# A change to a kernel

A Trainium2 kernel in Tile. Each change is traced through the code before it is run; then its result is given, and at the end why.

## The inputs

From the reference program:

~~~python
D_MODEL = 1024
BATCH = 1
SEQ = 512
DEPTH = 2
DEC_BATCH = 8
DEC_SEQ = 4
PAST_LEN = 1024
PAGE_SIZE = 128
N_HEADS_RET = 4
HD_RET = 128
D_RET = N_HEADS_RET * HD_RET
N_HEADS_ATT = 8
HD_ATT = 64
D_ATT = N_HEADS_ATT * HD_ATT
D_MIX = D_RET + D_ATT
D_IN = 4 * D_RET + 3 * D_ATT
SPLITS = (D_RET, 2 * D_RET, 3 * D_RET, 4 * D_RET, 4 * D_RET + D_ATT, 4 * D_RET + 2 * D_ATT)
DIL_PATTERNS = ((128, 1), (512, 4), (2048, 16))
WIN_MAX = 2048
RET_CHUNK = 128
D_FF = 2816
CONV_W = 3
ROPE_THETA = 10000.0
EPS = 1e-6
kernel_name = "hybrid_retention_dilated_attn_convffn_step"
_drawn_inputs = setup_inputs
def setup_inputs(seed: int = 0) -> dict:
    key = jax.random.key(seed)
    ks = jax.random.split(key, 20)
    f32 = jnp.float32
    nrm = lambda k, shape, scale: scale * jax.random.normal(k, shape, f32)
    w_ctx = min(WIN_MAX, PAST_LEN)
    return {
        "x_prompt": nrm(ks[0], (BATCH, SEQ, D_MODEL), 1.0),
        "x_sample": nrm(ks[1], (DEC_BATCH, DEC_SEQ, D_MODEL), 1.0),
        "cache_win_k": nrm(ks[2], (DEPTH, DEC_BATCH, w_ctx, N_HEADS_ATT, HD_ATT), 1.0),
        "cache_win_v": nrm(ks[3], (DEPTH, DEC_BATCH, w_ctx, N_HEADS_ATT, HD_ATT), 1.0),
        "state_ret": nrm(ks[4], (DEPTH, DEC_BATCH, N_HEADS_RET, HD_RET, HD_RET), 0.5),
        "state_conv": nrm(ks[5], (DEPTH, DEC_BATCH, CONV_W - 1, 2 * D_FF), 0.5),
        "norm1_w": 1.0 + nrm(ks[6], (DEPTH, D_MODEL), 0.02),
        "w_in": nrm(ks[7], (DEPTH, D_MODEL, D_IN), D_MODEL ** -0.5),
        "ret_gn_w": 1.0 + nrm(ks[8], (DEPTH, D_RET), 0.02),
        "w_out": nrm(ks[9], (DEPTH, D_MIX, D_MODEL), D_MIX ** -0.5),
        "norm2_w": 1.0 + nrm(ks[10], (DEPTH, D_MODEL), 0.02),
        "w_up": nrm(ks[11], (DEPTH, D_MODEL, 2 * D_FF), D_MODEL ** -0.5),
        "conv_w": nrm(ks[12], (DEPTH, CONV_W, 2 * D_FF), CONV_W ** -0.5),
        "conv_b": nrm(ks[13], (DEPTH, 2 * D_FF), 0.02),
        "w_down": nrm(ks[14], (DEPTH, D_FF, D_MODEL), D_FF ** -0.5),
        "final_norm_w": 1.0 + nrm(ks[15], (D_MODEL,), 0.02),
    }
def setup_inputs(seed=0):
    import zlib
    import numpy as np
    out = dict(_drawn_inputs(seed))
    spreads = {}
    factors = {'ret_gn_w': 4.656, 'final_norm_w': 8.177, 'conv_b': 4.267}
    for name, (base, spread) in spreads.items():
        noise = np.random.default_rng([zlib.crc32(name.encode()), seed]).standard_normal(out[name].shape)
        drawn = base * np.exp(spread * noise) if base else spread * noise
        out[name] = __import__('jax').numpy.asarray(drawn.astype(out[name].dtype))
    for name, factor in factors.items():
        out[name] = (out[name] * factor).astype(out[name].dtype)
    return out
~~~

## The kernel

This version passes the check below. Parts that the changes do not touch are left out, as marked.

~~~python
from contextlib import ExitStack
import numpy as np
import concourse.bass as bass
import concourse.tile as tile
from concourse import mybir
from concourse._compat import with_exitstack
F32 = mybir.dt.float32
F32R = mybir.dt.float32r
AF = mybir.ActivationFunctionType
OP = mybir.AluOpType
PSUM = bass.MemoryType.PSUM
DEPTH, D, SEQ, NB, T = 2, 1024, 512, 8, 4
PAST = 1024
NT = SEQ + NB * T
HC = NT // 2
PC = SEQ // 2
SC = NB * T // 2
KB = D // 128
ZB = 28
FB = 22
GROUPS = ((0, 5), (5, 10), (10, 14), (14, 18), (18, 22))
# ... lines 22 to 27 stand in the diff
_at = 0
for _n, _w in (("ident", 128), ("pbias", 512), ("sbias", 640), ("nbias", 256), ("dmask", 512), ("qdec", 512),
               ("kdec", 4), ("dmask_s", 128), ("kdec_s", 4), ("qdec_s", 16), ("own", 8)):
    CONST[_n] = (_at, _w)
# ... lines 32 to 34 left out
NPAR = 400
class Stream:
    def __init__(self, share):
        self.t = 0.0
# ... lines 39 to 69 stand in the diff
          consts_d, rope_d, y_o, kv_o, pret_o, sret_o, conv_o):
    nc = tc.nc
    pe, act, dve, pool, sp = nc.tensor, nc.scalar, nc.vector, nc.gpsimd, nc.sync
    cpool = ctx.enter_context(tc.tile_pool(name="consts", bufs=1))
    wpool = ctx.enter_context(tc.tile_pool(name="weights", bufs=1))
    work = ctx.enter_context(tc.tile_pool(name="work", bufs=1))
    psum = ctx.enter_context(tc.tile_pool(name="psum", bufs=1, space=PSUM))
    ctx.enter_context(tc.manual_schedule())
    st = Stream(0.7)
    uid = [0]
    def name(s):
# ... lines 81 to 87 stand in the diff
        return work.tile(shape, F32, name=name(s), tag=s, bufs=bufs)
    main = []
    halves = []
    def add_block(src, nk, rhs, evac, pre=None, hook=None):
        i = len(main)
        parts = [(0, nk)] if nk <= 4 else [(0, (nk + 1) // 2), ((nk + 1) // 2, nk)]
        main.append(dict(src=src, nk=nk, rhs=rhs, evac=evac, pre=pre, hook=hook, first=len(halves), parts=parts))
        for a, b in parts:
            halves.append((i, a, b))
    raw, split = {}, {}
    def load_w(i):
        if i < len(main):
            nk = main[i]["nk"]
            raw[i] = wpool.tile([128, nk, 128], F32, name=name("raw"), tag="raw", bufs=4)
            sp.dma_start(raw[i], main[i]["src"])
    def split_w(s):
        if s < len(halves):
            i, a, b = halves[s]
            hi = wpool.tile([128, b - a, 128], F32R, name=name("wh"), tag="wh", bufs=5)
            lo = wpool.tile([128, b - a, 128], F32R, name=name("wl"), tag="wl", bufs=5)
            act.activation(hi, raw[i][:, a:b, :], AF.Copy)
            dve.tensor_sub(lo, raw[i][:, a:b, :], hi.bitcast(F32))
            split[s] = (hi, lo)
    x = [cpool.tile([128, 2, HC], F32, name=f"x{n}") for n in range(KB)]
    par = cpool.tile([128, NPAR], F32, name="par")
    ones = cpool.tile([128, 128], F32, name="ones")
    eps = cpool.tile([128, 1], F32, name="eps")
    cst = cpool.tile([128, NCONST], F32, name="cst")
    C = {n: cst[:, a:a + w] for n, (a, w) in CONST.items()}
    ident = C["ident"]
    def load_consts():
        sp.dma_start(cst, consts_d)
    class Norm:
# ... lines 121 to 124 left out
        def feed(self, n, split_too=True):
            if split_too:
# ... lines 127 to 129 left out
                act.activation(h, x[n], AF.Copy, scale=w)
                dve.scalar_tensor_tensor(l, x[n], w, h.bitcast(F32), op0=OP.mult, op1=OP.subtract)
                self.h.append(h)
                self.l.append(l)
# ... lines 134 to 140 left out
        def finish(self):
            ps = psum.tile([128, 2, 512], F32, name=name("ps"), tag="main", bufs=2)
            for c in range(2):
                pe.matmul(ps[:, c, :HC], lhsT=ones, rhs=self.acc[:, c, :], start=True, stop=True)
            src = ps[:, :, :HC]
# ... lines 146 to 151 stand in the diff
            dve.tensor_mul(t, r, r)
            dve.tensor_mul(t, t, v)
            dve.scalar_tensor_tensor(r, t, 1.5, r, op0=OP.add, op1=OP.mult)
            self.rstd = r
            self.acc = None
    norms = [[Norm(0), Norm(2)], [Norm(1), Norm(3)], [Norm(4)]]
    def rhs_of(norm):
        return lambda k: (norm.h[k], norm.l[k])
    def two(ap, w):
        return ap.rearrange("p (c n) -> p c n", c=2)
    def scaled_out(ps, rstd, dst):
        dve.tensor_mul(two(dst[:, 0:SEQ], PC), ps[:, :, 0:PC], rstd[:, :, 0:PC])
        dve.tensor_mul(two(dst[:, SEQ:NT], SC), ps[:, :, PC:HC], rstd[:, :, PC:HC])
    def rotary_out(ps, cos, sin, half, dst):
        a = blk([128, 2, HC], F32, "ra")
        b = blk([128, 2, HC], F32, "rb")
        dve.tensor_mul(a, ps[:, :, :HC], cos)
        for q in range(0, 128, 2 * half):
            lo, hi = slice(q, q + half), slice(q + half, q + 2 * half)
            dve.tensor_mul(b[lo], ps[hi, :, :HC], sin[hi])
# ... lines 172 to 183 stand in the diff
    class Layer:
        pass
    def rope_tables(L, l, first):
        def load():
            tabs = []
            for j in (first, first + 1):
                t = blk([128, 2, HC], F32, "rope")
                sp.dma_start(t, rope_d[:, j])
                tabs.append(t)
            L.tab[first] = tabs
        return load
    def fold_tables(L, first, norm):
        for t in L.tab[first]:
            pool.tensor_mul(t, t, norm.rstd)
    def att_pair(L, l, hp):
        q, k, v = L.qa[hp], L.ka[hp], L.va[hp]
        ps = sec([128, 4, 128])
        for c in range(4):
            pe.transpose(ps[:, c, :], v[:, c * 128:(c + 1) * 128], ident)
        vt = blk([128, 4, 128], F32, "vt")
        act.activation(vt, ps, AF.Copy)
        yield 0.44, 1.5
        ps = sec([32, 128])
        pe.transpose(ps, v[:, SEQ:NT], ident)
        act.activation(L.vs[:, hp * 128:(hp + 1) * 128], ps, AF.Copy)
        L.va[hp] = None
        yield 0.11, 0.5
        po = None
# ... lines 212 to 231 stand in the diff
                    pe.transpose(ps[:, j, :], pr[s][:, j * 128:(j + 1) * 128], ident)
                pt = blk([128, 4, 128], F32, "pt")
                act.activation(pt[:, :i + 1, :], ps[:, :i + 1, :], AF.Copy)
                pts[s] = pt
                yield (i + 1) * 0.11, (1.5 if s else 0.0)
            if po is None:
                po = sec([128, 512])
            for j in range(i + 1):
                for s in range(2):
                    pe.matmul(po[64 * s:64 * s + 64, i * 128:(i + 1) * 128], lhsT=vt[:, j, 64 * s:64 * s + 64],
                              rhs=pts[s][:, j, :], start=j == 0, stop=j == i)
# ... lines 243 to 249 stand in the diff
        for hp in range(4):
            r = slice(32 * hp, 32 * hp + 32)
            pe.matmul(pa[r, :], lhsT=L.qpad[:, hp, b, :], rhs=kt[hp], start=True, stop=True,
                      tile_position=(0, 32 * hp))
        for hp in range(4):
            r = slice(32 * hp, 32 * hp + 32)
            pe.matmul(pb[r, 0:128], lhsT=L.qpad[:, hp, b, :], rhs=kt[4][:, hp * 128:(hp + 1) * 128],
                      start=True, stop=True, tile_position=(0, 32 * hp))
        for hp in range(4):
# ... lines 259 to 264 stand in the diff
        dve.tensor_tensor_reduce(p[:, 512:640], pb[:, :128], C["sbias"][:, 512:], -0.125, 3e38, OP.add, OP.min,
                                 m[:, 1:2])
        dve.tensor_tensor_reduce(p[:, 640:], pb[:, 128:], C["nbias"][:, b * 32:(b + 1) * 32], -0.125, 3e38, OP.add,
# ... lines 268 to 276 stand in the diff
        t1 = blk([128, 4, 128], F32, "pts")
        act.activation(t1, ps, AF.Copy)
        yield 0.44, 0.0
        ps = sec([128, 2, 128])
        pe.transpose(ps[:, 0, :], p[:, 512:640], ident)
        pe.transpose(ps[:32, 1, :], p[:, 640:672], ident)
# ... lines 283 to 289 stand in the diff
            for hp in range(4):
                r = slice(32 * hp, 32 * hp + 32)
                c = slice(hp * 128, hp * 128 + 128)
                if j < 4:
                    lhsT, rhs = t1[:, j, r], vt[j][:, c]
                elif j == 4:
                    lhsT, rhs = t2[:, 0, r], vt[4][:, c]
                else:
                    lhsT, rhs = t2[:32, 1, r], L.vs[:, c]
# ... lines 299 to 322 stand in the diff
            L.vt[b].append(t)
    def split_cat(L, k):
        h = blk([128, 2, HC], F32R, "ch")
        lo = blk([128, 2, HC], F32R, "cl")
        act.activation(h, L.cat[k], AF.Copy)
        dve.tensor_sub(lo, L.cat[k], h.bitcast(F32))
        L.cath[k] = (h, lo)
        L.cat[k] = None
    def ret_head(L, l, h):
        q, k, v = L.qr[h], L.kr[h], L.vr[h]
        ps = sec([128, 4, 128])
# ... lines 334 to 336 left out
        act.activation(kd, ps, AF.Copy, scale=C["kdec"][:, h:h + 1])
        qd = blk([128, 4, 128], F32, "qd")
        pool.tensor_mul(qd, q[:, :SEQ].rearrange("p (c i) -> p c i", c=4),
                        C["qdec"][:, None, h * 128:(h + 1) * 128].to_broadcast([128, 4, 128]))
        yield 0.44, 0.0
        ps = sec([128, 4, 128])
        for c in range(4):
            pe.transpose(ps[:, c, :], v[:, c * 128:(c + 1) * 128], ident)
        vt = blk([128, 4, 128], F32, "rv")
        act.activation(vt, ps, AF.Copy)
        yield 0.44, 0.0
        ps = sec([128, 4, 128])
# ... lines 349 to 352 left out
        dve.tensor_mul(sm, ps, C["dmask"][:, None, h * 128:(h + 1) * 128].to_broadcast([128, 4, 128]))
        yield 0.86, 0.0
        ps = sec([32, 4, 128])
# ... lines 356 to 358 left out
        act.activation(L.kds[:, h, :], ps[:, 0, :], AF.Copy, scale=C["kdec_s"][:32, h:h + 1])
        act.activation(L.vss[:, h, :], ps[:, 1, :], AF.Copy)
        dve.tensor_mul(L.sts[:, h, :], ps[:, 2, :32], C["dmask_s"][:32, h * 32:(h + 1) * 32])
        for b in range(NB):
            pool.tensor_mul(L.qdp[:, h, b, b * T:(b + 1) * T], q[:, SEQ + b * T:SEQ + (b + 1) * T],
                            C["qdec_s"][:, h * T:(h + 1) * T])
        yield 0.4, 0.5
        ps = sec([128, 4, 128])
        for c in range(4):
            pe.matmul(ps[:, c, :], lhsT=kd[:, c, :], rhs=vt[:, c, :], start=True, stop=True)
        ss = blk([128, 4, 128], F32, "ss")
# ... lines 370 to 376 stand in the diff
            pe.matmul(po[:, c, :], lhsT=sm[:, c, :], rhs=vt[:, c, :], start=True, stop=c == 0)
            if c:
                pe.matmul(po[:, c, :], lhsT=qd[:, c, :], rhs=ss[:, c - 1, :], start=False, stop=True)
        bst = small([128, 4, 6], "bst", 2)
        mv = small([128, 4, 2], "mv", 2)
        for c in range(4):
            dve.bn_stats(bst[:, c, :], po[:, c, :])
# ... lines 384 to 395 stand in the diff
        gw = par[:, P_GN + l * 4 + h:P_GN + l * 4 + h + 1]
        dve.scalar_tensor_tensor(L.cat[h][:, :, 0:PC], ps.rearrange("p (c a) n -> p c (a n)", c=2), gw,
                                 L.sg[h][:, :, 0:PC], op0=OP.mult, op1=OP.mult)
        yield 0.44, 0.0
    def ret_sample(L, l):
        po = sec([128, 128])
        for b in range(NB):
            for h in range(4):
                pe.matmul(po[32 * h:32 * h + 32, :], lhsT=L.qdp[:, h, b, :], rhs=L.s0[h][b // 4][:, b % 4, :],
                          start=b == 0, stop=False, tile_position=(0, 32 * h))
        for h in range(4):
            pe.matmul(po[32 * h:32 * h + 32, :], lhsT=L.sts[:, h, :], rhs=L.vss[:, h, :], start=False, stop=True,
                      tile_position=(0, 32 * h))
        bst = small([128, 6], "bst", 2)
        mv = small([128, 2], "mv", 2)
# ... lines 411 to 420 stand in the diff
            gw = par[:, P_GN + l * 4 + h:P_GN + l * 4 + h + 1]
# ... lines 422 to 440 stand in the diff
        L.tab = {}
        L.qa, L.ka, L.va = [None] * 4, [None] * 4, [None] * 4
        L.qr, L.kr, L.vr, L.sg = [None] * 4, [None] * 4, [None] * 4, [None] * 4
# ... lines 444 to 449 stand in the diff
            pool.memset(L.qpad, 0.0)
# ... lines 451 to 456 stand in the diff
            L.kds = small([32, 4, 128], "kds", 1)
            L.vss = small([32, 4, 128], "vss", 1)
            L.sts = small([32, 4, 32], "sts", 1)
        def va(hp):
            def evac(ps):
                if hp == 0:
# ... lines 463 to 476 stand in the diff
                L.qa[hp] = blk([128, NT], F32, "qa")
                rotary_out(ps, *L.tab[2], 32, L.qa[hp])
                for s in range(2):
                    r = slice(64 * s, 64 * s + 64)
# ... lines 481 to 508 stand in the diff
                L.vr[h] = blk([128, NT], F32, "vr")
                scaled_out(ps, norm.rstd, L.vr[h])
            return evac
        def kr(h):
            def evac(ps):
                L.kr[h] = blk([128, NT], F32, "kr")
                rotary_out(ps, *L.tab[0], 64, L.kr[h])
            return evac
        def qr(h):
            def evac(ps):
# ... lines 519 to 525 stand in the diff
        rhs = rhs_of(norm)
        order = []
        for hp in range(4):
            order += [(24 + hp, va(hp)), (20 + hp, ka(hp)), (16 + hp, qa(hp))]
        for h in range(4):
            order.append((12 + h, g(h)))
        for h in range(4):
            order += [(8 + h, vr(h)), (4 + h, kr(h)), (h, qr(h))]
        for n, (zb, evac) in enumerate(order):
            add_block(w_in[l, zb], KB, rhs, evac, pre=begin if n == 0 else None,
                      hook=norm.finish if n == 0 else None)
        def pre_att():
            norm.h, norm.l = [], []
            st.drain(f"att{l}")
            for k in range(4, 8):
                split_cat(L, k)
            for h in range(4):
                L.s0[h] = []
                for g in range(2):
# ... lines 545 to 566 stand in the diff
        def add_att(n):
            return lambda ps: dve.tensor_add(x[n], x[n], ps[:, :, :HC])
        def add_ret(n):
            def evac(ps):
# ... lines 571 to 577 left out
            add_block(w_out[l, n, :, 0:4, :], 4, lambda k: L.cath[k], add_ret(n), pre=pre_ret if n == 0 else None)
    def ffn(l):
        norm, nxt = norms[l][1], norms[l + 1][0]
        F = Layer()
        F.y = {}
        rhs = rhs_of(norm)
        def begin():
# ... lines 585 to 591 stand in the diff
            pool.tensor_copy(us[:, :, 0:2], F.ctx[:, blkno])
            dve.tensor_mul(two(u[:, 2:514], PC), ps[:, :, 0:PC], norm.rstd[:, :, 0:PC])
# ... lines 594 to 629 stand in the diff
                dve.tensor_add(x[n], x[n], ps[:, :, :HC])
                if last:
                    nxt.feed(n, l + 1 < DEPTH)
            return evac
        def add_up(gi):
            for j in range(*GROUPS[gi]):
                add_block(w_up[l, j], KB, rhs, up_g(j), pre=begin if j == 0 else None,
                          hook=norm.finish if j == 0 else None)
                add_block(w_up[l, FB + j], KB, rhs, up_v(j))
        def add_down(gi):
# ... lines 640 to 645 stand in the diff
                add_block(w_down[l, n, :, a:b, :], b - a, lambda k, a=a: F.y[a + k], down(n, last),
                          pre=free if n == 0 and gi else None)
        add_up(0)
        for gi in range(1, len(GROUPS)):
# ... lines 650 to 652 left out
    for l in range(DEPTH):
        mixer(l)
        ffn(l)
    sp.dma_start(par, params_d)
    dve.memset(ones, 1.0)
    dve.memset(eps, EPS)
    sp.dma_start(x[0], xin[:, 0])
    sp.dma_start(x[1], xin[:, 1])
    load_w(0)
    for n in range(2, KB):
        sp.dma_start(x[n], xin[:, n])
    load_w(1)
    load_w(2)
    load_consts()
    norms[0][0].feed(0)
    split_w(0)
    for n in range(1, 4):
        norms[0][0].feed(n)
    split_w(1)
    for n in range(4, KB):
        norms[0][0].feed(n)
    split_w(2)
    for i, b in enumerate(main):
        load_w(i + 3)
        if b["pre"]:
            b["pre"]()
        nk = b["nk"]
        ps = psum.tile([128, 2, 512], F32, name=name("ps"), tag="main", bufs=2)
        for pi, (a, e) in enumerate(b["parts"]):
            s = b["first"] + pi
            split_w(s + 3)
            wh, wl = split.pop(s)
            for k in range(a, e):
                xh, xl = b["rhs"](k)
                for w, r, first, last in ((wh, xh, k == 0, False), (wh, xl, False, False),
                                          (wl, xh, False, k == nk - 1)):
                    for c in range(2):
                        pe.matmul(ps[:, c, :HC], lhsT=w[:, k - a, :], rhs=r[:, c, :], start=first, stop=last)
                if b["hook"] and k == 5:
                    b["hook"]()
                st.main(0.7)
        raw.pop(i)
        b["evac"](ps)
    st.drain("")
    fin = norms[DEPTH][0]
    fin.finish()
    for n in range(KB):
        o = blk([128, 2, HC], F32, "yo")
        w = par[:, P_NORM + 32 + n:P_NORM + 33 + n]
        dve.scalar_tensor_tensor(o, x[n], w, fin.rstd, op0=OP.mult, op1=OP.mult)
        sp.dma_start(y_o[:, n], o)
def _tables():
# ... lines 705 to 707 left out
    def put(n, a):
        o, w = CONST[n]
        out[:a.shape[0], o:o + w] = a.reshape(a.shape[0], w)
# ... lines 711 to 725 left out
    nb = np.zeros((128, NB, NB * T), int)
    for b in range(NB):
        for tt in range(T):
            dd = t[:, 0] - tt
            nb[:, b, b * T + tt] = np.where(dd < 0, 0, 1 + 2 * (dd == 0))
    put("nbias", bias(nb))
    scale = f(128 ** -0.5)
    diff = (j - i).astype(f)
    dm = np.stack([np.where(diff >= 0, np.exp(np.maximum(diff, 0) * lg[h]), 0) * scale for h in range(4)], axis=1)
# ... lines 735 to 737 left out
    put("kdec", (np.exp((f(127) - np.arange(128, dtype=f))[:, None] * lg[None, :]) * scale).astype(f))
    a = np.arange(32)
    same = (a[:, None] // T) == (a[None, :] // T)
    ds = (a[None, :] - a[:, None]).astype(f)
    put("dmask_s", np.stack([np.where(same & (ds >= 0), np.exp(np.maximum(ds, 0) * lg[h]), 0) * scale
                             for h in range(4)], axis=1).astype(f))
    put("kdec_s", (np.exp((f(T - 1) - (a % T).astype(f))[:, None] * lg[None, :]) * scale).astype(f))
    put("qdec_s", np.broadcast_to(np.exp((np.arange(T, dtype=f) + 1)[None, None, :] * lg[None, :, None]),
                                  (128, 4, T)).astype(f))
    put("own", (a[:, None] // T == np.arange(NB)[None, :]).astype(f))
    rope = np.zeros((128, 4, 2, HC), f)
    p = np.arange(NT)
    p = np.where(p < SEQ, p, PAST + (p - SEQ) % T).astype(f)
# ... lines 751 to 758 left out
def _chunk(a):
    p = a[..., :SEQ].reshape(a.shape[:-1] + (2, PC))
    s = a[..., SEQ:].reshape(a.shape[:-1] + (2, SC))
    return np.concatenate([p, s], axis=-1)
def _layout(i):
    g = {k: np.asarray(v) for k, v in i.items()}
    a = {}
    tok = np.concatenate([g["x_prompt"].reshape(SEQ, D), g["x_sample"].reshape(NB * T, D)])
    a["xin"] = _chunk(tok.T.reshape(KB, 128, NT).transpose(1, 0, 2))
    def w(n):
        m = g[n]
        return m.reshape(DEPTH, m.shape[1] // 128, 128, m.shape[2] // 128, 128).transpose(0, 3, 2, 1, 4)
# ... lines 771 to 775 left out
    k = k.reshape(DEPTH, NB, PAST, 4, 128)
    kn = k[:, :, 512:].transpose(0, 1, 3, 4, 2)
    ko = k[:, :, old].transpose(0, 1, 4, 3, 2).reshape(DEPTH, NB, 1, 128, 512)
    a["kc"] = np.concatenate([kn, ko], axis=2)
    v = v.reshape(DEPTH, NB, PAST, 512)
    a["vc"] = np.concatenate([v[:, :, 512:].reshape(DEPTH, NB, 4, 128, 512),
                              v[:, :, old].reshape(DEPTH, NB, 1, 128, 512)], axis=2)
    a["s0"] = g["state_ret"].transpose(0, 2, 3, 1, 4)
    a["sctx"] = g["state_conv"].reshape(DEPTH, NB, 2, 2 * FB, 128).transpose(0, 4, 3, 1, 2)
    cw = np.concatenate([g["conv_w"], g["conv_b"][:, None]], axis=1).reshape(DEPTH, 4, 2 * FB, 128)
    norm = np.concatenate([g["norm1_w"], g["norm2_w"], g["final_norm_w"][None]]).reshape(5, KB, 128)
    gn = g["ret_gn_w"].reshape(DEPTH, 4, 128)
    a["params"] = np.concatenate([cw.transpose(3, 0, 2, 1).reshape(128, -1), norm.transpose(2, 0, 1).reshape(128, -1),
# ... lines 789 to 791 left out
_INS = ["xin", "w_in", "w_out", "w_up", "w_down", "kc", "vc", "s0", "sctx", "params", "consts", "rope"]
_OUTS = {"y_o": (128, KB, 2, HC), "kv_o": (DEPTH, 2, 4, 128, NT), "pret_o": (DEPTH, 4, 128, 128),
         "sret_o": (DEPTH, 4, 128, NB, 128), "conv_o": (DEPTH, 128, 2 * FB, 18)}
def kernel(**inputs):
    import concourse.bacc as bacc
    from concourse.bass_utils import run_bass_kernel_spmd as run
    arrays = _layout(inputs)
    nc = bacc.Bacc("TRN2", target_bir_lowering=False, num_devices=1)
    args = [nc.dram_tensor(n, arrays[n].shape, F32, kind="ExternalInput").ap() for n in _INS]
# ... lines 801 to 804 left out
    y, kv, pret, sret, conv = (np.asarray(r[n]) for n in _OUTS)
    y = np.concatenate([y[..., :PC].reshape(128, KB, SEQ), y[..., PC:].reshape(128, KB, NB * T)], axis=-1)
    y = y.transpose(2, 1, 0).reshape(NT, D)
    kv = kv.transpose(0, 1, 4, 2, 3).reshape(DEPTH, 2, NT, 8, 64)
    kvp, kvs = kv[:, :, :SEQ], kv[:, :, SEQ:].reshape(DEPTH, 2, NB, T, 8, 64)
    conv = conv.transpose(0, 3, 2, 1).reshape(DEPTH, 18, 2 * FB * 128)
    return (y[:SEQ].reshape(1, SEQ, D), y[SEQ:].reshape(NB, T, D), kvp[:, 0][:, None], kvp[:, 1][:, None],
            pret[:, None], conv[:, None, :2], kvs[:, 0], kvs[:, 1], sret.transpose(0, 3, 1, 2, 4),
            conv[:, 2:].reshape(DEPTH, NB, 2, 2 * FB * 128))
~~~

## The check

Each version is built for the chip and then run in the instruction-level simulator with its race detector on. The run must end, and the outputs must be finite and agree with the reference within bounds. A version can fail by a data race, a semaphore race, a deadlock, NaN or inf, wrong values, a read of memory that it has not written, or a refusal by the build. The simulator fills memory that was never written with NaN and refuses most reads of bytes that still belong to an earlier tile. Tile gives a tile its slot at its first write; tiles of one tag take their slots in the order in which the code first writes them, while other ready work may be reordered; a deadlock over slots is found when the kernel is built.

## Change 1, to the kernel above

~~~diff
--- before.py
+++ after.py
@@ -22,6 +22,7 @@
 EPS = 1e-6
 NEG = -1e30
 BLK = 562
+NBLK = 47
 DECAY = [float(np.exp(np.float32(128.0) * np.log1p(-np.exp2(np.float32(-5.0 - h))))) for h in range(4)]
 DECAY_S = [float(np.exp(np.float32(4.0) * np.log1p(-np.exp2(np.float32(-5.0 - h))))) for h in range(4)]
 CONST = {}
@@ -39,31 +40,33 @@
         self.credit = 0.0
         self.share = share
         self.gens = []
-    def spawn(self, gen, delay, name):
-        self.gens.append([self.t + delay, gen, name])
+    def spawn(self, gen, delay, name, free=False):
+        self.gens.append([self.t + delay, gen, name, free])
     def _run(self, g):
         try:
-            cost, lat = next(g[1])
+            step = next(g[1])
         except StopIteration:
             self.gens.remove(g)
-            return 0.0
+            return
+        cost, lat = step[:2]
         self.t += cost
+        self.credit -= cost
         g[0] = self.t + lat
-        return cost
+        g[3] = len(step) > 2
+    def _one(self, gated):
+        ready = [g for g in self.gens if g[0] <= self.t and (g[3] or not gated or self.credit > 0)]
+        free = [g for g in ready if g[3]]
+        if ready:
+            self._run((free or ready)[0])
+        return bool(ready)
     def main(self, cost):
         self.t += cost
-        self.credit = min(self.credit + self.share * cost, 6.0)
-        while self.credit > 0:
-            ready = [g for g in self.gens if g[0] <= self.t]
-            if not ready:
-                break
-            self.credit -= self._run(ready[0])
+        self.credit = min(self.credit + self.share * cost, 4.0)
+        while self._one(True):
+            pass
     def drain(self, name):
         while any(g[2].startswith(name) for g in self.gens):
-            ready = [g for g in self.gens if g[0] <= self.t]
-            if ready:
-                self._run(ready[0])
-            else:
+            if not self._one(False):
                 self.t = min(g[0] for g in self.gens)
 @with_exitstack
 def trunk(ctx: ExitStack, tc: tile.TileContext, xin, w_in, w_out, w_up, w_down, kc, vc, s0, sctx_d, params_d,
@@ -81,7 +84,15 @@
         uid[0] += 1
         return f"{s}_{uid[0]}"
     def blk(shape, dt=F32, s="b"):
-        return work.tile(shape, dt, name=name(s), tag="blk", bufs=48)
+        return work.tile(shape, dt, name=name(s), tag="blk", bufs=NBLK)
+    def later(delay, nm, f):
+        def gen():
+            f()
+            return
+            yield
+        st.spawn(gen(), delay, nm, True)
+    def store(dst, src, delay=2.0):
+        later(delay, "store", lambda: sp.dma_start(dst, src))
     def sec(shape):
         return psum.tile(shape, F32, name=name("sec"), tag="sec", bufs=4)
     def small(shape, s, bufs):
@@ -146,6 +157,7 @@
             r = blk([128, 2, HC], F32, "rstd")
             v = blk([128, 2, HC], F32, "var")
             t = blk([128, 2, HC], F32, "tmp")
+            act.preload_act_table_set("natural_log_exp_and_others")
             act.activation(r, src, AF.Ln, bias=eps, scale=1.0 / D)
             dve.tensor_scalar(v, src, -0.5 / D, -0.5 * EPS, op0=OP.mult, op1=OP.add)
             act.activation(r, r, AF.Exp, scale=-0.5)
@@ -172,12 +184,13 @@
             dve.tensor_mul(b[hi], ps[lo, :, :HC], sin[lo])
         pool.tensor_add(two(dst[:, 0:SEQ], PC), a[:, :, 0:PC], b[:, :, 0:PC])
         pool.tensor_add(two(dst[:, SEQ:NT], SC), a[:, :, PC:HC], b[:, :, PC:HC])
-    def rsqrt_small(out, var, n, tag):
-        v = small([128, n], tag + "v", 2)
-        t = small([128, n], tag + "t", 2)
+    def rsqrt_small(out, var, n):
+        v = small([128, n], "rsv", 2)
+        t = small([128, n], "rst", 2)
         act.activation(out, var, AF.Ln, bias=eps)
+        act.activation(out, out, AF.Exp, scale=-0.5)
         dve.tensor_scalar(v, var, -0.5, -0.5 * EPS, op0=OP.mult, op1=OP.add)
-        act.activation(out, out, AF.Exp, scale=-0.5)
+        yield 0.0, 0.8, True
         dve.tensor_mul(t, out, out)
         dve.tensor_mul(t, t, v)
         dve.scalar_tensor_tensor(out, t, 1.5, out, op0=OP.add, op1=OP.mult)
@@ -212,20 +225,25 @@
         pts = {}
         for i in range(4):
             n = (i + 1) * 128
-            pr = []
+            pr, ms = [], []
             for s in range(2):
                 r = slice(64 * s, 64 * s + 64)
                 ps = sec([128, 512])
                 pe.matmul(ps[:, :n], lhsT=q[r, i * 128:(i + 1) * 128], rhs=k[r, 0:n], start=True, stop=True)
                 p = blk([128, 512], F32, "p")
-                m = small([128, 4], "pm", 4)
+                m = small([128, 4], "pm", 6)
                 dve.tensor_tensor_reduce(p[:, :n], ps[:, :n], C["pbias"][:, 512 - n:], -0.125, 3e38, OP.add, OP.min,
                                          m[:, 0:1])
                 act.activation(p[:, :n], p[:, :n], AF.Exp, bias=m[:, 0:1], scale=-1.0, accum_out=m[:, 1:2])
-                dve.reciprocal(m[:, 2:3], m[:, 1:2])
-                pool.tensor_scalar(p[:, :n], p[:, :n], m[:, 2:3], None, op0=OP.mult)
                 pr.append(p)
-                yield n * 4 / 2400 + 0.02, (3.0 if s else 0.0)
+                ms.append(m)
+                if s == 0:
+                    yield n * 4 / 2400 + 0.02, 0.0
+            yield n * 4 / 2400 + 0.02, 1.2 + n / 500, True
+            for s in range(2):
+                dve.reciprocal(ms[s][:, 2:3], ms[s][:, 1:2])
+                dve.tensor_scalar(pr[s][:, :n], pr[s][:, :n], ms[s][:, 2:3], None, op0=OP.mult)
+            yield 0.0, 1.2
             for s in range(2):
                 ps = sec([128, 4, 128])
                 for j in range(i + 1):
@@ -243,7 +261,10 @@
             yield (i + 1) * 0.22, 0.0
         act.activation(L.cat[4 + hp][:, :, 0:PC], two(po, PC), AF.Copy)
         L.qa[hp] = L.ka[hp] = None
-    def att_sample(L, l, b):
+    def att_front(L, l, b):
+        while L.pending > 1:
+            yield 0.0, 0.7, True
+        L.pending += 1
         kt = L.kt.pop(b)
         pa = sec([128, 512])
         pb = sec([128, 160])
@@ -259,6 +280,9 @@
             r = slice(32 * hp, 32 * hp + 32)
             pe.matmul(pb[r, 128:160], lhsT=L.qpad[:, hp, b, :], rhs=L.ks[:, hp, :],
                       start=True, stop=True, tile_position=(0, 32 * hp))
+        load_v(L, l, b)
+        if b + 1 < NB:
+            load_k(L, l, b + 1)
         p = small([128, 672], "sp", 2)
         m = small([128, 8], "sm", 3)
         dve.tensor_tensor_reduce(p[:, :512], pa, C["sbias"][:, :512], -0.125, 3e38, OP.add, OP.min, m[:, 0:1])
@@ -268,9 +292,10 @@
                                  OP.min, m[:, 2:3])
         dve.tensor_reduce(m[:, 3:4], m[:, 0:3], axis=mybir.AxisListType.X, op=OP.min)
         act.activation(p, p, AF.Exp, bias=m[:, 3:4], scale=-1.0, accum_out=m[:, 4:5])
+        yield 1.3, 3.2, True
         dve.reciprocal(m[:, 5:6], m[:, 4:5])
         dve.tensor_scalar(p, p, m[:, 5:6], None, op0=OP.mult)
-        yield 1.2, 4.0
+        yield 0.0, 1.0
         ps = sec([128, 4, 128])
         for j in range(4):
             pe.transpose(ps[:, j, :], p[:, j * 128:(j + 1) * 128], ident)
@@ -283,7 +308,9 @@
         t2 = blk([128, 2, 128], F32, "ptn")
         act.activation(t2[:, 0, :], ps[:, 0, :], AF.Copy)
         act.activation(t2[:32, 1, :], ps[:32, 1, :], AF.Copy)
-        yield 0.22, 1.5
+        yield 0.22, 0.0
+        st.spawn(att_back(L, l, b, t1, t2), 1.5, f"att{l}")
+    def att_back(L, l, b, t1, t2):
         vt = L.vt.pop(b)
         po = sec([128, 128])
         for j in range(6):
@@ -299,24 +326,28 @@
                 pe.matmul(po[r, :], lhsT=lhsT, rhs=rhs, start=j == 0, stop=j == 5, tile_position=(0, 32 * hp))
         o = small([128, 128], "so", 2)
         act.activation(o, po, AF.Copy)
-        if b + 2 < NB:
-            load_kv(L, l, b + 2)
         yield 1.4, 1.2
         ps = sec([128, 4, 32])
         pe.transpose(ps.rearrange("p a b -> p (a b)"), o, ident)
         for s in range(2):
             act.activation(L.os[64 * s:64 * s + 64, :, b, :], ps[64 * s:64 * s + 64, :, 4 * s:4 * s + 4], AF.Copy)
         yield 0.11, 0.0
+        L.pending -= 1
+        L.done += 1
+        if L.done == NB:
+            att_sample_done(L)
     def att_sample_done(L):
         for hp in range(4):
             dst = L.cat[4 + hp][:, :, PC:HC]
             pool.tensor_copy(dst, L.os[:, hp].rearrange("p (c b) t -> p c (b t)", c=2))
-    def load_kv(L, l, b):
-        L.kt[b], L.vt[b] = [], []
+    def load_k(L, l, b):
+        L.kt[b] = []
         for j in range(5):
             t = blk([128, 512], F32, "kt")
             sp.dma_start(t, kc[l, b, j])
             L.kt[b].append(t)
+    def load_v(L, l, b):
+        L.vt[b] = []
         for j in range(5):
             t = blk([128, 512], F32, "vt")
             sp.dma_start(t, vc[l, b, j])
@@ -370,7 +401,7 @@
         dve.tensor_copy(ss[:, 0, :], ps[:, 0, :])
         for c in range(1, 4):
             dve.scalar_tensor_tensor(ss[:, c, :], ss[:, c - 1, :], DECAY[h], ps[:, c, :], op0=OP.mult, op1=OP.add)
-        pool.dma_start(pret_o[l, h], ss[:, 3, :])
+        store(pret_o[l, h], ss[:, 3, :])
         yield 0.86, 1.8
         po = sec([128, 4, 128])
         for c in range(4):
@@ -384,12 +415,13 @@
         for c in range(4):
             dve.bn_aggr(mv[:, c, :], bst[:, c, :])
         rs = small([128, 4], "rs", 2)
-        rsqrt_small(rs, mv[:, :, 1], 4, "rs4")
+        L.kr[h] = L.qr[h] = L.vr[h] = None
+        yield 1.5, 1.4, True
+        yield from rsqrt_small(rs, mv[:, :, 1], 4)
         on = blk([128, 4, 128], F32, "on")
         for c in range(4):
             dve.tensor_scalar(on[:, c, :], po[:, c, :], mv[:, c, 0:1], rs[:, c:c + 1], op0=OP.subtract, op1=OP.mult)
-        L.kr[h] = L.qr[h] = L.vr[h] = None
-        yield 1.5, 5.0
+        yield 0.0, 1.5
         ps = sec([128, 4, 128])
         for c in range(4):
             pe.transpose(ps[:, c, :], on[:, c, :], ident)
@@ -411,10 +443,11 @@
         dve.bn_stats(bst, po)
         dve.bn_aggr(mv, bst)
         rs = small([128, 1], "rs", 2)
-        rsqrt_small(rs, mv[:, 1:2], 1, "rs4")
+        yield 2.1, 0.8, True
+        yield from rsqrt_small(rs, mv[:, 1:2], 1)
         on = small([128, 128], "so", 2)
         dve.tensor_scalar(on, po, mv[:, 0:1], rs, op0=OP.subtract, op1=OP.mult)
-        yield 2.1, 4.0
+        yield 0.0, 0.5
         ps = sec([128, 128])
         pe.transpose(ps, on, ident)
         for h in range(4):
@@ -422,19 +455,25 @@
             dve.scalar_tensor_tensor(L.cat[h][:, :, PC:HC], two(ps[:, 32 * h:32 * h + 32], SC), gw,
                                      L.sg[h][:, :, PC:HC], op0=OP.mult, op1=OP.mult)
         yield 0.11, 0.5
-    def ret_state(L, l, h):
-        for g in range(2):
-            bd = work.tile([32, 4, 128], F32, name=name("bd"), tag="bd", bufs=2)
-            pool.tensor_mul(bd, L.vss[:, None, h, :].to_broadcast([32, 4, 128]),
-                            C["own"][:32, g * 4:g * 4 + 4, None].to_broadcast([32, 4, 128]))
-            ps = sec([128, 4, 128])
-            pe.matmul(ps.rearrange("p a b -> p (a b)"), lhsT=L.kds[:, h, :], rhs=bd.rearrange("p a b -> p (a b)"),
-                      start=True, stop=True)
-            s = L.s0[h][g]
-            dve.scalar_tensor_tensor(s, s, DECAY_S[h], ps, op0=OP.mult, op1=OP.add)
-            pool.dma_start(sret_o[l, h, :, g * 4:g * 4 + 4, :], s)
-            yield 0.9, 0.0
-        L.s0[h] = None
+    def ret_state(L, l):
+        for h in range(4):
+            bds = []
+            for g in range(2):
+                bd = work.tile([32, 4, 128], F32, name=name("bd"), tag="bd", bufs=3)
+                dve.tensor_mul(bd, L.vss[:, None, h, :].to_broadcast([32, 4, 128]),
+                               C["own"][:32, g * 4:g * 4 + 4, None].to_broadcast([32, 4, 128]))
+                bds.append(bd)
+            yield 0.0, 1.5
+            for g in range(2):
+                ps = sec([128, 4, 128])
+                pe.matmul(ps.rearrange("p a b -> p (a b)"), lhsT=L.kds[:, h, :],
+                          rhs=bds[g].rearrange("p a b -> p (a b)"), start=True, stop=True)
+                s = L.s0[h][g]
+                dve.scalar_tensor_tensor(s, s, DECAY_S[h], ps, op0=OP.mult, op1=OP.add)
+                store(sret_o[l, h, :, g * 4:g * 4 + 4, :], s)
+                yield 0.9, 0.0
+            L.s0[h] = None
+            yield 0.0, 0.0, True
     def mixer(l):
         L = Layer()
         norm = norms[l][0]
@@ -444,6 +483,7 @@
         L.cat = [None] * 8
         L.cath = [None] * 8
         L.kt, L.vt, L.s0 = {}, {}, [None] * 4
+        L.have, L.pending, L.done = set(), 0, 0
         def begin():
             rope_tables(L, l, 2)()
             L.qpad = work.tile([128, 4, NB, 32], F32, name=name("qpad"), tag="qpad", bufs=1)
@@ -451,6 +491,31 @@
             L.ks = small([128, 4, 32], "ks", 1)
             L.vs = small([32, 512], "vs", 1)
             L.os = small([128, 4, NB, T], "os", 1)
+            def wait(what):
+                while what not in L.have:
+                    yield 0.0, 0.7, True
+                yield 0.0, 3.0
+            def pairs(which):
+                for hp in which:
+                    yield from wait(("qa", hp))
+                    yield from att_pair(L, l, hp)
+                L.have.add(("pairs", which))
+            def samples():
+                yield from wait(("pairs", (0, 2)))
+                load_k(L, l, 0)
+                yield 0.0, 4.0
+                yield from wait(("pairs", (1, 3)))
+                for b in range(NB):
+                    yield from att_front(L, l, b)
+            def heads():
+                for h in range(4):
+                    yield from wait(("qr", h))
+                    yield from ret_head(L, l, h)
+                yield from ret_sample(L, l)
+            st.spawn(pairs((0, 2)), 0.0, f"att{l}")
+            st.spawn(pairs((1, 3)), 0.0, f"att{l}")
+            st.spawn(samples(), 0.0, f"att{l}")
+            st.spawn(heads(), 0.0, f"ret{l}")
         def start_ret():
             L.qdp = work.tile([128, 4, NB, 32], F32, name=name("qdp"), tag="qpad2", bufs=1)
             pool.memset(L.qdp, 0.0)
@@ -463,14 +528,14 @@
                     fold_tables(L, 2, norm)
                 L.va[hp] = blk([128, NT], F32, "va")
                 scaled_out(ps, norm.rstd, L.va[hp])
-                pool.dma_start(kv_o[l, 1, hp], L.va[hp])
+                store(kv_o[l, 1, hp], L.va[hp])
             return evac
         def ka(hp):
             def evac(ps):
                 L.ka[hp] = blk([128, NT], F32, "ka")
                 rotary_out(ps, *L.tab[2], 32, L.ka[hp])
                 pool.tensor_copy(L.ks[:, hp, :], L.ka[hp][:, SEQ:])
-                pool.dma_start(kv_o[l, 0, hp], L.ka[hp])
+                store(kv_o[l, 0, hp], L.ka[hp])
             return evac
         def qa(hp):
             def evac(ps):
@@ -481,28 +546,28 @@
                     pool.tensor_copy(L.qpad[r, hp, :, 4 * s:4 * s + 4],
                                      L.qa[hp][r, SEQ:].rearrange("p (b t) -> p b t", b=NB))
                 L.cat[4 + hp] = blk([128, 2, HC], F32, "cat")
-                st.spawn(att_pair(L, l, hp), 4.0, f"att{l}")
+                L.have.add(("qa", hp))
                 if hp == 3:
                     L.tab.pop(2)
-                    load_kv(L, l, 0)
-                    load_kv(L, l, 1)
-                    def all_b():
-                        for b in range(NB):
-                            yield from att_sample(L, l, b)
-                        att_sample_done(L)
-                        yield 0.0, 0.0
-                    st.spawn(all_b(), 8.0, f"att{l}")
             return evac
         def g(h):
             def evac(ps):
                 L.sg[h] = blk([128, 2, HC], F32, "sg")
                 dve.tensor_mul(L.sg[h], ps[:, :, :HC], norm.rstd)
-                if h == 3:
-                    for i in range(4):
-                        act.activation(L.sg[i], L.sg[i], AF.Silu)
+                e = blk([128, 2, HC], F32, "eg")
+                act.activation(e, L.sg[h], AF.Exp, scale=-1.0)
+                def gen():
+                    dve.tensor_scalar(e, e, 1.0, None, op0=OP.add)
+                    dve.reciprocal(e, e)
+                    dve.tensor_mul(L.sg[h], L.sg[h], e)
+                    return
+                    yield
+                st.spawn(gen(), 1.0, f"g{l}", True)
+                if h == 0:
                     rope_tables(L, l, 0)()
+                    start_ret()
+                if h == 1:
                     fold_tables(L, 0, norm)
-                    start_ret()
             return evac
         def vr(h):
             def evac(ps):
@@ -519,7 +584,7 @@
                 L.qr[h] = blk([128, NT], F32, "qr")
                 rotary_out(ps, *L.tab[0], 64, L.qr[h])
                 L.cat[h] = blk([128, 2, HC], F32, "catr")
-                st.spawn(ret_head(L, l, h), 4.0, f"ret{l}")
+                L.have.add(("qr", h))
                 if h == 3:
                     L.tab.pop(0)
             return evac
@@ -545,22 +610,16 @@
                     t = blk([128, 4, 128], F32, "s0")
                     sp.dma_start(t, s0[l, h, :, g * 4:g * 4 + 4, :])
                     L.s0[h].append(t)
-            def chain():
-                while any(gg[2].startswith(f"ret{l}") for gg in st.gens):
-                    yield 0.0, 2.0
-                yield from ret_sample(L, l)
-            def chain2():
-                while any(gg[2].startswith(f"ret{l}") or gg[2].startswith(f"rs{l}") for gg in st.gens):
-                    yield 0.0, 2.0
-                for h in range(4):
-                    yield from ret_state(L, l, h)
-            st.spawn(chain(), 0.0, f"rs{l}")
-            st.spawn(chain2(), 0.0, f"rt{l}")
+            def state():
+                while L.have.isdisjoint([("s0", l)]):
+                    yield 0.0, 1.0, True
+                yield from ret_state(L, l)
+            st.spawn(state(), 0.0, f"rt{l}")
         def pre_ret():
             for k in range(4, 8):
                 L.cath[k] = None
             st.drain(f"ret{l}")
-            st.drain(f"rs{l}")
+            L.have.add(("s0", l))
             for k in range(4):
                 split_cat(L, k)
         n2 = norms[l][1]
@@ -585,7 +644,7 @@
             F.ctx = work.tile([128, 2 * FB, NB, 2], F32, name=name("ctx"), tag="ctx", bufs=1)
             sp.dma_start(F.ctx, sctx_d[l])
             F.last = work.tile([128, 2 * FB, 18], F32, name=name("last"), tag="last", bufs=1)
-        def conv(ps, blkno):
+        def conv(ps, blkno, out):
             u = blk([128, BLK], F32, "u")
             us = u[:, 514:562].rearrange("p (b j) -> p b j", j=6)
             pool.memset(u[:, 0:2], 0.0)
@@ -594,36 +653,46 @@
             dve.tensor_mul(u[:, 514:562].rearrange("p (c b j) -> p c b j", c=2, j=6)[:, :, :, 2:6],
                            ps[:, :, PC:HC].rearrange("p c (b t) -> p c b t", t=T),
                            norm.rstd[:, :, PC:HC].rearrange("p c (b t) -> p c b t", t=T))
-            pool.tensor_copy(F.last[:, blkno, 0:2], u[:, 512:514])
-            pool.tensor_copy(F.last[:, blkno, 2:18].rearrange("p (b j) -> p b j", j=2), us[:, :, 4:6])
             w = [par[:, P_CONV + (l * 44 + blkno) * 4 + j:P_CONV + (l * 44 + blkno) * 4 + j + 1] for j in range(4)]
             c = blk([128, BLK - 2], F32, "c")
             act.activation(c, u[:, 2:562], AF.Identity, bias=w[3], scale=w[2])
+            pool.tensor_copy(F.last[:, blkno, 0:2], u[:, 512:514])
+            pool.tensor_copy(F.last[:, blkno, 2:18].rearrange("p (b j) -> p b j", j=2), us[:, :, 4:6])
+            yield 0.0, 2.0, True
             dve.scalar_tensor_tensor(c, u[:, 1:561], w[1], c, op0=OP.mult, op1=OP.add)
             dve.scalar_tensor_tensor(c, u[:, 0:560], w[0], c, op0=OP.mult, op1=OP.add)
-            return c
+            out.append(c)
         def up_g(j):
             def evac(ps):
-                c = conv(ps, j)
-                act.activation(c, c, AF.Silu)
-                F.g = c
+                def gen():
+                    out = []
+                    yield from conv(ps, j, out)
+                    yield 0.0, 1.2, True
+                    act.activation(out[0], out[0], AF.Silu)
+                    F.g = out[0]
+                st.spawn(gen(), 0.1, "ffn", True)
             return evac
         def up_v(j):
             def evac(ps):
-                c = conv(ps, FB + j)
-                g = F.g
-                y = blk([128, 2, HC], F32, "y")
-                pool.tensor_mul(y[:, :, 0:PC], two(g[:, 0:512], PC), two(c[:, 0:512], PC))
-                tail = lambda t: t[:, 512:560].rearrange("p (c b j) -> p c b j", c=2, j=6)[:, :, :, 2:6]
-                pool.tensor_mul(y[:, :, PC:HC].rearrange("p c (b t) -> p c b t", t=T), tail(g), tail(c))
-                h = blk([128, 2, HC], F32R, "yh")
-                lo = blk([128, 2, HC], F32R, "yl")
-                act.activation(h, y, AF.Copy)
-                dve.tensor_sub(lo, y, h.bitcast(F32))
-                F.y[j] = (h, lo)
-                if j == FB - 1:
-                    pool.dma_start(conv_o[l], F.last)
-                    norm.h, norm.l = [], []
+                def gen():
+                    out = []
+                    yield from conv(ps, FB + j, out)
+                    c, g = out[0], F.g
+                    y = blk([128, 2, HC], F32, "y")
+                    pool.tensor_mul(y[:, :, 0:PC], two(g[:, 0:512], PC), two(c[:, 0:512], PC))
+                    tail = lambda t: t[:, 512:560].rearrange("p (c b j) -> p c b j", c=2, j=6)[:, :, :, 2:6]
+                    pool.tensor_mul(y[:, :, PC:HC].rearrange("p c (b t) -> p c b t", t=T), tail(g), tail(c))
+                    yield 0.0, 2.8, True
+                    h = blk([128, 2, HC], F32R, "yh")
+                    act.activation(h, y, AF.Copy)
+                    yield 0.0, 0.8, True
+                    lo = blk([128, 2, HC], F32R, "yl")
+                    dve.tensor_sub(lo, y, h.bitcast(F32))
+                    F.y[j] = (h, lo)
+                    if j == FB - 1:
+                        store(conv_o[l], F.last)
+                        norm.h, norm.l = [], []
+                st.spawn(gen(), 0.1, "ffn", True)
             return evac
         def down(n, last):
             def evac(ps):
@@ -640,6 +709,7 @@
             a, b = GROUPS[gi]
             last = gi == len(GROUPS) - 1
             def free():
+                st.drain("ffn" if last else "none")
                 for j in range(*GROUPS[gi - 1]):
                     F.y.pop(j)
             for n in range(KB):
~~~

### Trace

1. Hunks in order.
- `NBLK = 47`: the shared tag `blk` drops from 48 slots to 47.
- `Stream`: entries gain a `free` flag, the credit cap goes from 6.0 to 4.0, and free steps ignore credit.
- `later` and `store`: output DMAs move from the Pool queue to SP, issued about 2.0 later.
- `finish` preloads an activation table set.
- `rsqrt_small` becomes a generator with tags `rsv` and `rst`.
- `att_pair` defers its normalization; `pm` goes from 4 to 6.
- `att_sample` splits into `att_front` and `att_back`; `load_kv` splits into `load_k` and `load_v`.
- `ret_head` and `ret_sample` hold `po` over more yields; `ret_state` prebuilds `bd` (2 to 3 slots).
- `begin` spawns the pairs, samples and heads up front.
- `g(h)` computes silu from Exp.
- `pre_att` and `pre_ret` change which chains are spawned and drained.
- `conv`, `up_g` and `up_v` become generators, so PSUM `ps` is read after `evac` returns.
- `free` drains `ffn`.

2. Scheduler. Can `while self._one(True)` spin for ever? Waiting generators yield `0.0, 0.7, True`, which moves `g[0]` past `t`. The one `0.0, 0.0, True`, in `ret_state`, is followed by a step that ends in `yield 0.0, 1.5` or by the end. In `drain`, `self.t = min(g[0] ...)` advances time. Entries hold four fields everywhere. The loop ends.

3. Deferred PSUM read. The `main` tag has 2 slots. `up_g(0)` is block i: its `evac` spawns a generator at `t + 0.1`. Block i+1 allocates its own `ps`, runs k=0, and `st.main(0.7)` makes the free generator ready, so `conv` issues every read of block i's `ps` there. Block i+2 allocates after that. A middle group and the last behave alike, and down blocks (`nk` 5 or 4) also call `st.main` at k=0.

4. The hook at k=5 of the first up block takes a second `main` tile. The block before it is an output projection with an immediate `evac`. `finish` issues its reads of that tile at once, so a free slot exists for block i+1 while block i's tile still waits for `conv`. Slots come from a free pool, so nothing circular follows.

5. `F.g`. `up_g(j)` at time 0: conv at 0.7, second half at about 2.7, Silu and `F.g = out[0]` at about 4.2. The matching `up_v` evacuates at 5.6 or later and reads `F.g` after its own `yield 0.0, 2.0, True`, near 8.4. The next `up_g` evacuates at 11.2 and overwrites `F.g` after 15. Side-work costs stretch both lines by the same `t`. The pairing holds; before the last down group `st.drain("ffn" if last ...)` completes `F.y`, and earlier groups finish while other blocks run, if the unseen lines 650 to 652 order them as an up group ahead of the previous down group.

6. `L.s0`. `ret_sample` reads `L.s0[h][b // 4]`, which `pre_att` fills only after `st.drain(f"att{l}")`, and that drain also runs `heads`. Could `ret_sample` run while `L.s0[h]` is still `None`? `qr(3)` evacuates just before `pre_att`, with no `st.main` between. From there `heads` needs the 3.0 wait and all of `ret_head(3)`, about 11 of cost and latency, so near 14. The drain would have to last that long. Pairs cost about 37 in all. `qa(3)` comes after block 11, and its pair ends near block 17. Eight samples at about 7 each, with a block worth up to 9.5 of `t`, end near block 24. `qr(3)` is block 27. The margin is several blocks plus 14, so the load comes first.

7. Attention flow. `samples` waits for both pair sets, and `load_k(0)` precedes `att_front(0)`. `att_front(b)` loads v(b) and k(b+1); at b=7 `if b + 1 < NB` skips the last. `att_back` pops `L.vt[b]`, written by that load. `L.done == NB` fires `att_sample_done` once, inside a generator named `att{l}`, so the drain covers it before `split_cat`.

8. `sec` has 4 slots. Two pairs hold two `po`, a head holds one, and other tiles are consumed inside their step: 3 + 1. In `att_front`, `pa` and `pb` are both live, but the pairs have ended, so it is 2 plus the head's `po`. `ret_sample` plus `att_back` also fits.

9. Small tags. `pm`: two pairs, two tiles each, 4 of 6. `sp`: one front at a time, 1 of 2. `bd`: two per head, and both matmuls are issued before the next head's pair. `so`: at most two `att_back` outputs and one from `ret_sample`; a third would only wait for a transpose that PE can issue.

10. Space. `blk` loses one 562 × 4 = 2248-byte slot; `bd` adds 4 × 128 × 4 = 2048; `pm` adds two 16-byte tiles, padded. Growth is about nil.

11. `blk` pressure, the main question: does 47 deadlock? Assuming the norm operands sit in `blk` (lines 127 to 129 are left out), block 18 holds 16 + `rstd` 1 + rope 2 + `cat` 4 + `sg` 4 + the head's four = 31. At the start of `att_front(b+1)`: vt(b) 5, vt(b+1) 5, kt(b+2) 5, `t1` and `t2` 2, giving 48, plus up to about five head temporaries.

12. Step 11 exceeds 47, but excess only waits if the releasing work can proceed. `att_back(b)` releases vt(b), `t1` and `t2`, seven slots. Its PE matmuls use tiles already written and follow by about 1.5 in time, hence within a few k steps. SP stalls at kt(b+2), but weights run three blocks ahead (`load_w(i + 3)`), so PE reaches `att_back` without SP. The front's `pa` and `pb` reads go into `sp`, not `blk`. No cycle appears, though a starved head near blocks 21 to 24 leaves little room; the exact total cannot be formed.

13. Stores on SP. `store(kv_o[l, 1, hp], L.va[hp])` reads a tile that nothing later writes; `ss` and `s` are final when stored. The last `st.drain("")` matches every name, so every store is issued. `conv_o` follows the last copies into `F.last`.

14. Operands and values. `dve.tensor_scalar` on `pr` and `dve.tensor_mul` into `bd` use SBUF only. Pool still touches no PSUM: `conv`'s PSUM reads are `dve.tensor_mul`. The gate is x/(1+exp(-x)), finite for these inputs, and its generator runs blocks before `ret_head` reads `L.sg`. The Trainium skill confirms the set `natural_log_exp_and_others` holds both exp and ln; a later Silu needs another set, which is loaded before such an activation.

15. Weighing. No certain fault was found. The riskiest new access is the late read of the matmul PSUM tile in `conv`, closed by `st.spawn(gen(), 0.1, "ffn", True)` with `st.main(0.7)` at the next block's k=0. The main remaining risk is a slot deadlock in `blk` with 47 slots. The forecast is a pass, with deadlock as the likeliest alternative.

Verdict before the run: it passes the check (chance of passing: 66 in 100).

### Result

The version deadlocked.

~~~text
DeadlockException: Deadlock detected!
Tile kt_470_2356 (needed by I-2357, InstDMACopy from kernel.py::347) is waiting for a slot of tag 'blk' of pool 'work' (bufs=47); all of that tag's slots are held by cat_119_664, cat_199_1042, cat_269_1388, cat_69_395, kd_454_2309, kr_394_2021, kt_467_2350, kt_468_2352, kt_469_2354, ptn_459_2323, pts_457_2318, qd_455_2311, qr_442_2231, rope_297_1514, rope_298_1516, rstd_47_225, sg_295_1510, sg_325_1631, sg_343_1729, sg_361_1825, vr_373_1918, vt_430_2204, vt_431_2206, vt_432_2208, vt_433_2210, vt_434_2212, vt_462_2340, vt_463_2342, vt_464_2344, vt_465_2346, vt_466_2348, xh_12_116, xh_15_123, xh [cut]
If the tiles on a line above must be live at the same time, raise bufs= for their tag or give some of them another tag.
  line 872, in kernel: with tile.TileContext(nc) as tc:
~~~

## Trying a fix

Step 11 found the excess that step 12 excused. At `kt_470` the two `vt` fives, `pts_457`, `ptn_459` and three `kt` meet head 0's `kd_454`, `qd_455`; the cut list likely ends in 16 norm operands: 47 held. `att_back` is issued too late. The gate must cover `vt` release.

~~~diff
--- before.py
+++ after.py
@@ -263,5 +263,5 @@
         L.qa[hp] = L.ka[hp] = None
     def att_front(L, l, b):
-        while L.pending > 1:
+        while L.pending > 0:
             yield 0.0, 0.7, True
         L.pending += 1
@@ -310,5 +310,5 @@
         act.activation(t2[:32, 1, :], ps[:32, 1, :], AF.Copy)
         yield 0.22, 0.0
-        st.spawn(att_back(L, l, b, t1, t2), 1.5, f"att{l}")
+        st.spawn(att_back(L, l, b, t1, t2), 1.5, f"att{l}", True)
     def att_back(L, l, b, t1, t2):
         vt = L.vt.pop(b)
@@ -327,4 +327,5 @@
         o = small([128, 128], "so", 2)
         act.activation(o, po, AF.Copy)
+        L.pending -= 1
         yield 1.4, 1.2
         ps = sec([128, 4, 32])
@@ -333,5 +334,4 @@
             act.activation(L.os[64 * s:64 * s + 64, :, b, :], ps[64 * s:64 * s + 64, :, 4 * s:4 * s + 4], AF.Copy)
         yield 0.11, 0.0
-        L.pending -= 1
         L.done += 1
         if L.done == NB:
@@ -367,7 +367,4 @@
         kd = blk([128, 4, 128], F32, "kd")
         act.activation(kd, ps, AF.Copy, scale=C["kdec"][:, h:h + 1])
-        qd = blk([128, 4, 128], F32, "qd")
-        pool.tensor_mul(qd, q[:, :SEQ].rearrange("p (c i) -> p c i", c=4),
-                        C["qdec"][:, None, h * 128:(h + 1) * 128].to_broadcast([128, 4, 128]))
         yield 0.44, 0.0
         ps = sec([128, 4, 128])
@@ -394,4 +391,7 @@
             pool.tensor_mul(L.qdp[:, h, b, b * T:(b + 1) * T], q[:, SEQ + b * T:SEQ + (b + 1) * T],
                             C["qdec_s"][:, h * T:(h + 1) * T])
+        qd = blk([128, 4, 128], F32, "qd")
+        pool.tensor_mul(qd, q[:, :SEQ].rearrange("p (c i) -> p c i", c=4),
+                        C["qdec"][:, None, h * 128:(h + 1) * 128].to_broadcast([128, 4, 128]))
         yield 0.4, 0.5
         ps = sec([128, 4, 128])
~~~

A front now starts only after the previous back has issued its last reads of `vt`, `t1` and `t2`, so samples hold at most 12 slots instead of 17 or more. With 27 standing tiles and six in a head the count is 45. Finished heads add one each and the next `vr` one, so head 2 could still reach 48 if samples run late. The feed-forward part may hide another overflow. No space is added. Chance of passing: 55 in 100.

The patched version deadlocked.

~~~text
DeadlockException: Deadlock detected!
Tile so_624_3219 (needed by I-3220, InstActivation from kernel.py::328) is waiting for a slot of tag 'so' of pool 'work' (bufs=2); all of that tag's slots are held by so_552_2849, so_590_3042.
If the tiles on a line above must be live at the same time, raise bufs= for their tag or give some of them another tag.
  line 872, in kernel: with tile.TileContext(nc) as tc:
~~~

### A second try, on top of the first

The `blk` message is gone, so the first cause stood, but the first patch fell short: it opened a fault of its own. `so_624`, written by `act.activation(o, po, AF.Copy)` in `att_back`, waits while `so_552` and `so_590` hold both `so` slots. Each `o` is released by the transpose in the second step of its `att_back`. After `yield 1.4, 1.2` that step needs credit and stands behind samples and heads in `st.gens`. With `L.pending -= 1` moved ahead of that yield, the gate no longer bounds such waiting steps, while first steps run free. Three `o` tiles therefore come before the first transpose. Those transposes follow on PE, behind matmuls that need later ACT work. The second step has to be issued on time; freeing it keeps the `blk` cure, which returning the decrement would loosen.

~~~diff
--- before.py
+++ after.py
@@ -328,5 +328,5 @@
         act.activation(o, po, AF.Copy)
         L.pending -= 1
-        yield 1.4, 1.2
+        yield 1.4, 1.2, True
         ps = sec([128, 4, 32])
         pe.transpose(ps.rearrange("p a b -> p (a b)"), o, ident)
~~~

The second step of `att_back` becomes ready 1.2 after its first and ignores credit, while the next back needs a whole front of about 6 first. So one `o` is live at a time, and the `on` of `ret_sample` makes two at most. Its cost of 0.11 barely shifts the heads. The front's gate is unchanged, hence samples keep their bound of 12 in `blk`. Head 2 near late samples and the feed-forward tiles remain unproved and may hide another overflow. Chance of passing: 58 in 100.

The patched version passed the check.

The run confirms that the two patches together end both deadlocks; the patched version was not run on a chip. The free first step of `att_back` and the later `qd` were never tested apart from the front gate. "which returning the decrement would loosen" is false: behind `L.pending > 0` a later decrement would hold the next front longer. Given up is a front's overlap with the previous back's first step. `on` in `ret_sample` shares `so`, and its transpose still needs credit.

## Why change 1 failed

A slot frees only after its tile's last reader, and those readers must not queue behind work that needs the slot. Before the change `load_kv(L, l, b + 2)` followed the `vt` matmuls of sample b in the same step. The change put the loads ahead of `att_back`, and `heads` can write `rv`, another `blk` tile, between the two. The second fault has the same rule in `so`: the old gate counted backs until their transpose.

On a chip. The build stops while the instructions are being ordered, so no program exists and nothing reaches a chip.

The trace in hindsight. Step 12 went wrong. It dismissed step 11's need above 47 with "No cycle appears", assuming that `att_back` follows "within a few k steps" and that PE reaches it because weights run ahead. Beyond SP and PE it named only the front's `pa` and `pb` reads. Printed code shows `heads` ahead of `att_back` in `st.gens`, `rv` written by `act.activation(vt, ps, AF.Copy)` with a `blk` slot, and `split_w` using ACT too. The message names only the waiting `kt` tile; the wait through `rv` and `split_w` is inferred from the code.

Step 11's total also needs correction. It counted the head's four, but no `catr` is among the printed holders. With the likely 16 norm operands the base is 30, plus 17 for the samples, plus `kd` and `qd`: 49, not 48 plus temporaries.

Step 7 recorded that `att_front(b)` loads v(b) and k(b+1) without noticing that, with `L.pending` at 1, no yield separates the spawn of `att_back` from the next front's loads.

Step 9 said of `so` that a third tile "would only wait for a transpose that PE can issue". Once the first patch moved the decrement, a third did wait and the build deadlocked. The patched version frees that step.

To carry over. When a change prefetches into a shared tag before the spawned consumer of the previous set has issued its reads, count the live slots there. If the need exceeds `bufs`, follow every engine that must advance before the releasing reads, not just the loading queue. When a gate is moved, recount every tag that it bounded.
